# A change to a kernel

A Trainium2 kernel in Tile for eight cores. Each change is traced through the code before it is run; then its result is given, and at the end why.

## The inputs

From the reference program:

~~~python
D_MODEL = 2048
BATCH = 1
SEQ = 256
DEPTH = 2
RET_HEADS = 4
RET_HEAD_DIM = D_MODEL // 8
RET_V_DIM = D_MODEL // 8
RET_W = RET_HEADS * RET_HEAD_DIM
RET_VW = RET_HEADS * RET_V_DIM
RET_CHUNK = 128
ROPE_BASE = 10000.0
LRU_W = D_MODEL // 2
LRU_BLOCKS = 8
LRU_BW = LRU_W // LRU_BLOCKS
LRU_CONV = 4
LRU_C = 8.0
MOBA_HEADS = 16
MOBA_HEAD_DIM = D_MODEL // MOBA_HEADS
MOBA_W = MOBA_HEADS * MOBA_HEAD_DIM
MOBA_BLOCK = 256
MOBA_TOPK = 3
MOBA_QCHUNK = 32
REL_BUCKETS = 32
REL_MAX_DIST = 128
D_FF = 11 * D_MODEL // 4
FFN_CONV = 3
EPS = 1e-6
EV_IN = 3 * RET_W + RET_VW + 2 * LRU_W
EV_CAT = RET_VW + LRU_W
OD_IN = 3 * MOBA_W
kernel_name = "hybrid_retention_rglru_moba_convffn"
_drawn_inputs = setup_float32
def setup_float32(seed: int = 0) -> dict:
    key = jax.random.key(0)
    ks = jax.random.split(key, 24)
    ne = (DEPTH + 1) // 2
    no = DEPTH // 2
    f32 = jnp.float32
    def nrm(k, shape, fan):
        return jax.random.normal(k, shape, f32) * (fan ** -0.5)
    def gain(k, shape):
        return 1.0 + 0.02 * jax.random.normal(k, shape, f32)
    def small(k, shape):
        return 0.01 * jax.random.normal(k, shape, f32)
    u = jax.random.uniform(ks[11], (ne, LRU_W), f32, minval=0.9, maxval=0.999)
    p = u ** (1.0 / LRU_C)
    lam = jnp.log(p) - jnp.log1p(-p)
    return {
        "x": jax.random.normal(ks[0], (BATCH, SEQ, D_MODEL), f32),
        "norm_mix": gain(ks[1], (DEPTH, D_MODEL)),
        "norm_ffn": gain(ks[2], (DEPTH, D_MODEL)),
        "ev_w_in": nrm(ks[3], (ne, D_MODEL, EV_IN), D_MODEL),
        "ret_norm": gain(ks[4], (ne, RET_VW)),
        "lru_conv_w": nrm(ks[5], (ne, LRU_CONV, LRU_W), LRU_CONV),
        "lru_conv_b": small(ks[6], (ne, LRU_W)),
        "lru_w_a": nrm(ks[7], (ne, LRU_BLOCKS, LRU_BW, LRU_BW), LRU_BW),
        "lru_b_a": small(ks[8], (ne, LRU_W)),
        "lru_w_i": nrm(ks[9], (ne, LRU_BLOCKS, LRU_BW, LRU_BW), LRU_BW),
        "lru_b_i": small(ks[10], (ne, LRU_W)),
        "lru_lambda": lam,
        "ev_w_out": nrm(ks[12], (ne, EV_CAT, D_MODEL), EV_CAT),
        "od_w_in": nrm(ks[13], (no, D_MODEL, OD_IN), D_MODEL),
        "q_norm": gain(ks[14], (no, MOBA_HEAD_DIM)),
        "k_norm": gain(ks[15], (no, MOBA_HEAD_DIM)),
        "od_w_out": nrm(ks[16], (no, MOBA_W, D_MODEL), MOBA_W),
        "rel_bias": 0.1 * jax.random.normal(ks[17], (REL_BUCKETS, MOBA_HEADS), f32),
        "ffn_w_up": nrm(ks[18], (DEPTH, D_MODEL, 2 * D_FF), D_MODEL),
        "ffn_conv_w": nrm(ks[19], (DEPTH, FFN_CONV, 2 * D_FF), FFN_CONV),
        "ffn_conv_b": small(ks[20], (DEPTH, 2 * D_FF)),
        "ffn_w_down": nrm(ks[21], (DEPTH, D_FF, D_MODEL), D_FF),
    }
def setup_float32(seed=0):
    import zlib
    import numpy as np
    out = dict(_drawn_inputs(seed))
    spreads = {}
    factors = {'norm_ffn': 2.71,
     'ret_norm': 6.013,
     'lru_conv_b': 2.689,
     'lru_b_a': 64.0,
     'lru_b_i': 54.247,
     'q_norm': 8.0,
     'k_norm': 8.0,
     'rel_bias': 26.333,
     'ffn_conv_b': 5.542}
    for name, (base, spread) in spreads.items():
        noise = np.random.default_rng([zlib.crc32(name.encode()), seed]).standard_normal(out[name].shape)
        drawn = base * np.exp(spread * noise) if base else spread * noise
        out[name] = __import__('jax').numpy.asarray(drawn.astype(out[name].dtype))
    for name, factor in factors.items():
        out[name] = (out[name] * factor).astype(out[name].dtype)
    return out
def setup_inputs():
    return {k: jnp.asarray(v).astype(jnp.bfloat16) for k, v in setup_float32(0).items()}
~~~

## The kernel

This version passes the check below. Parts that the changes do not touch are left out, as marked.

~~~python
import math
import numpy as np
import ml_dtypes
import concourse.bass as bass
from concourse import mybir
BF = mybir.dt.bfloat16
F16 = mybir.dt.float16
F32 = mybir.dt.float32
ALU = mybir.AluOpType
ACT = mybir.ActivationFunctionType
AX = mybir.AxisListType
EPS = 1e-6
# ... lines 13 to 23 left out
def _constants():
# ... lines 25 to 29 left out
    trig = np.ascontiguousarray(np.stack([cos, sin], 1)).astype(np.float16)
# ... lines 31 to 48 left out
def kernel(tc, ins, outs):
# ... lines 50 to 59 left out
    rr_d = nc.dram_tensor("rr_scratch", [2, 384], BF)
    pid = nc.partition_id()
    V, S, P, T, SP = nc.vector, nc.scalar, nc.gpsimd, nc.tensor, nc.sync
    import contextlib
    es = contextlib.ExitStack()
    with es:
        cp = es.enter_context(tc.sbuf_pool(name="const", bufs=1))
        wp = es.enter_context(tc.sbuf_pool(name="wts", bufs=1))
        bp = es.enter_context(tc.sbuf_pool(name="bufs", bufs=1))
        sp = es.enter_context(tc.sbuf_pool(name="work", bufs=2))
        pm = es.enter_context(tc.psum_pool(name="pm", bufs=5))
        pa = es.enter_context(tc.psum_pool(name="pa", bufs=3))
        def ct(shape, dt, name):
            return cp.tile(shape, dt, name=name, tag=name)
        def bt(shape, dt, tag):
# ... lines 75 to 82 stand in the diff
            "rcx": "ssq0 s8 mx sm",
        }.items():
            for nm in names.split():
                groups_[nm] = g_
        nbufs = {"s05": 8, "h05": 4, "h25": 2, "b1k": 6, "b2k": 3, "rcx": 6}
        def wk(shape, dt, tag):
            g_ = groups_.get(tag, tag)
            return sp.tile(shape, dt, name=tag, tag=g_, bufs=nbufs.get(g_, 2))
        def mm_ps(shape, dt=F32):
            return pm.tile(shape, dt, name="mm", tag="mm")
        def ax_ps(shape, dt=F32):
            return pa.tile(shape, dt, name="ax", tag="ax")
        bulk = []
        def bulk_dma(depth=3, **kw):
            ins_ = SP.dma_start(**kw)
            if len(bulk) >= depth:
                tc.add_manual_dep(ins_.ins, bulk[-depth].ins.name,
                                  mybir.DependencyInfo(mybir.DependencyClass.Sync, mybir.DependencyReason.DATA),
                                  reason="pace bulk loads")
            bulk.append(ins_)
            return ins_
        rows = ct([128, 128], BF, "rows")
        V.memset(rows[:], 0.0)
        S.dma_start(out=rows[0:16, :], in_=ins["norm_mix"][0, :].rearrange("(a b) -> a b", b=128))
        xtok = []
        idb = ct([128, 256], BF, "idb")
        S.dma_start(out=idb[:], in_=idb_d[:, :])
# ... lines 110 to 115 left out
        S.dma_start(out=idf[:], in_=idf_d[:, :])
# ... lines 117 to 120 left out
        role, hh = pid % 2, pid // 2
        col0 = [hh * 256 + 1024 * g_ + role * dr for g_, dr in enumerate((4096, 4096, 1024))]
        trig = bt([128, 2, 256], F16, "tabs")
        pcc = ct([128, 257], F32, "pcc")
        lwai = ct([128, 2, 2, 128], BF, "lwai")
        idh = ct([128, 128], F16, "idh")
        xsl = bt([128, 2, 256], BF, "xsl")
        for g_ in range(3):
# ... lines 129 to 160 left out
        for gv in range(2):
# ... lines 162 to 173 left out
        P.dma_start(out=rel[0:32, :], in_=ins["rel_bias"][:, :])
        oneh = wk([33, 384], BF, "pr")
        P.dma_start(out=oneh[:], in_=oneh_d[:, :])
        oneb = ct([128, 385], BF, "oneb")
        V.memset(oneb[:, 0:128], 1.0 / 128)
        V.memset(oneb[:, 128:129], 1.0 / 2048)
        V.memset(oneb[:, 129:257], 1.0 / 256)
        V.memset(oneb[:, 257:385], 1.0)
        epsc = ct([128, 1], F32, "epsc")
        V.memset(epsc[:], EPS)
        cols = ct([128, 128], F32, "cols")
        tp = ax_ps([128, 128], BF)
        T.transpose(tp[:, 0:16], rows[0:16, :], idb[0:16, 0:16])
        V.tensor_copy(cols[:, 0:16], tp[:, 0:16])
        mhalf = ct([128, 4], F32, "mhalf")
        V.memset(mhalf[:], -0.5)
        def rsq(dst, src, w):
# ... lines 191 to 204 stand in the diff
            for hb in range(2):
                ps = mm_ps([128, 8, 128], BF)
                for j in range(8):
                    k = 8 * hb + j
                    T.transpose(ps[:, j, :], xtok[n][:, 128 * k:128 * k + 128], idb[:, 0:128])
                V.tensor_tensor(out=xg[:, 8 * hb:8 * hb + 8, :], in0=ps[:],
                                in1=cols[:, 8 * hb:8 * hb + 8].unsqueeze(2).to_broadcast([128, 8, 128]), op=ALU.mult)
            xg0.append(xg)
            junk = bt([128, 2048], BF, "hr11")
            ssq = wk([128, 1], F32, "ssq0")
            S.activation(out=junk[:], in_=xtok[n][:], func=ACT.Square, scale=1.0 / math.sqrt(2048.0), accum_out=ssq[:])
            S.activation(out=ssq[:], in_=ssq[:], func=ACT.Ln, bias=epsc[:])
            S.activation(out=ssq[:], in_=ssq[:], func=ACT.Exp, scale=-0.5)
            ps = ax_ps([128, 128])
            T.matmul(ps[:], lhsT=ssq[:].to_broadcast([128, 128]), rhs=idf[:], start=True, stop=True)
            rb = wk([128, 128], F32, f"rb{n}")
            S.copy(rb[:], ps[:])
            st0.append(rb)
        def C(j):
            return cols[:, j:j + 1]
        def load_out(src, tag):
            t = wp.tile([128, 16, 256], BF, name=tag, tag="wout")
# ... lines 227 to 244 stand in the diff
            for q in range(4):
                t = wp.tile([128, 2, 6, 256], BF, name=f"wdn{q}", tag=f"wdn{q}")
                for R in range(2):
                    bulk_dma(out=t[:, R, 0:5, :], in_=src[2 * q + R, 0:640, :].rearrange("(j p) c -> p j c", p=128))
                    P.memset(t[64:128, R, 5, :], 0.0)
                    bulk_dma(out=t[0:64, R, 5, :], in_=src[2 * q + R, 640:704, :])
                ts.append(t)
            return ts
        def load_in1():
            src = ins["od_w_in"][0].rearrange("(k p) (g c) -> p k g c", p=128, c=2048)
            ts = []
            for q in range(4):
                t = wp.tile([128, 4, 3, 256], BF, name=f"win1{q}", tag=f"win{q}")
                for g in range(3):
                    bulk_dma(out=t[:, :, g, :], in_=src[:, 4 * q:4 * q + 4, g, bass.ds(pid * 256, 256)])
# ... lines 260 to 266 stand in the diff
            S.activation(out=sq[:], in_=xres[:, n], func=ACT.Square)
            V.tensor_tensor(out=pay[:, 0:256].rearrange("p (a t) -> p a t", a=2), in0=xres[:, n],
                            in1=cols2[:, gcol:gcol + 2].unsqueeze(2).to_broadcast([128, 2, 128]), op=ALU.mult)
            return pay, sq
        def x_send(cc, sem, pre, every):
            pay, sq = pre
            ps = ax_ps([128, 1])
            for j in range(2):
                T.matmul(ps[:], lhsT=sq[:, j, :], rhs=oneb[:, 128:129], start=(j == 0), stop=(j == 1))
            S.copy(pay[:, 256:258].bitcast(F32), ps[:])
            inc = cc.remote_dma_broadcast_einops(every[:].bitcast(F32), pay[:].bitcast(F32), remote_sem=sem, repeat="R p f -> S p R f")
            cc.wait_inc(sem, inc, acquire=[every[:]])
        def adv(g, n=None):
            while n is None or n > 0:
                if next(g, None) is None:
                    return
                n = None if n is None else n - 1
# ... lines 284 to 290 stand in the diff
        hidA = [bt([128, 3, 128], BF, f"hida{n}") for n in range(2)]
        hidB = [bt([128, 3, 128], BF, f"hidb{n}") for n in range(2)]
        for n in range(2):
            V.memset(hidB[n][64:128, 2, :], 0.0)
        usb, last_gelu = [], []
        def ffn_up(l, n, gi, every, st, cc, sems, recv):
            wup = wup_l[l]
            groups = [[0, 5, 1, 6], [2, 7, 3, 8], [4, 9, 10]]
            hs = [hidA[n], hidB[n]]
            grp = groups[gi]
            ps = mm_ps([128, 4, 128])
            for s, ft in enumerate(grp):
                for k in range(16):
# ... lines 304 to 310 stand in the diff
                    V.tensor_tensor(out=usn(n, grp[s:s + w_]), in0=ps[:, s:s + w_, :],
                                    in1=rb[:].unsqueeze(1).to_broadcast([128, w_, 128]), op=ALU.mult)
            cvs = {}
            for s, ft in enumerate(grp):
                c = wk([128, 128], F32, f"cv{s}")
                if ft < 5:
                    wc = [5 * (3 * l + k) + ft for k in range(3)]
                    bc = 66 + 5 * l + ft
                elif ft < 10:
# ... lines 320 to 326 left out
                S.activation(out=c[:], in_=usb[0][:, sl, o + 2:o + 130], func=ACT.Identity,
                             scale=cols2[:, wc[2]:wc[2] + 1], bias=cols2[:, bc:bc + 1])
# ... lines 329 to 343 left out
            if gi == 1 or gi == 2:
                i = gi - 1
                inc = cc.remote_dma_broadcast_einops(recv[i][:], hs[i][:].rearrange("p a t -> p (a t)"), remote_sem=sems[i], repeat="R p f -> S p R f")
                cc.wait_inc(sems[i], inc, acquire=[recv[i][:]])
        slot = {ft: i for i, ft in enumerate([0, 5, 1, 6, 2, 7, 3, 8, 4, 9, 10])}
# ... lines 349 to 351 left out
        def ffn_down(l, recv, ps):
            wdn = wdn_l[l]
            first = True
            for i in range(2):
                for R in range(8):
                    for j in range(3):
                        jj = 3 * i + j
                        last = i == 1 and R == 7 and j == 2
                        for f in range(2):
                            bank_mm(ps[:, f, :], wdn[R // 2][:, R % 2, jj, 128 * f:128 * f + 128],
                                    recv[i][:, R, 128 * j:128 * j + 128], first, last)
                            first = False
# ... lines 364 to 370 stand in the diff
        h_r = [[bt([128, 8, 384], BF, f"hr{n}{i}") for i in range(2)] for n in range(2)]
        es.enter_context(tc.manual_schedule(engines={mybir.EngineType.PE}))
        with tc.collective(replica_groups=GROUPS, sems=12,
                           shared_outs=[t[:] for t in (*cat_r, *lru_r, *x_r, *x2_r, *h_r[0], *h_r[1])]) as cc:
# ... lines 375 to 382 stand in the diff
            state = bt([128, 2, 256], F16, "state")
            lrp = bt([128, 2, 2, 128], F16, "sgp")
            V.memset(lrp[:], 0.0)
# ... lines 386 to 394 stand in the diff
            rbs = [st0[n][:].unsqueeze(1).to_broadcast([128, 2, 128]) for n in range(2)]
            qk = [wk([128, 2, 2, 128], F16, "qk") for n in range(2)]
            xcl, gls, tri = (xg0[i // 2][:, 16 + 4 * (i % 2):20 + 4 * (i % 2), :].rearrange("p (b h) t -> p b (h t)", b=2) for i in range(3))
            project(0, 0)
            cols2 = ct([128, 128], F32, "cols2")
            tp = ax_ps([128, 128], BF)
            T.transpose(tp[:, 0:34], rows[0:34, :], idb[0:34, 0:34])
            V.tensor_copy(cols[:, 16:34], tp[:, 16:34])
            dv = ct([128, 12], F32, "dv")
            V.tensor_scalar(out=dv[:, 0:2], in0=cols[:, 16:18], scalar1=0.5, scalar2=None, op0=ALU.mult)
            lt = ct([128, 8], F32, "lt")
            lam = cols[:, 32:34]
            V.scalar_tensor_tensor(out=lt[:, 0:2], in0=lam, scalar=-1.0, in1=lam, op0=ALU.mult, op1=ALU.max)
            S.activation(out=lt[:, 2:4], in_=lt[:, 0:2], func=ACT.Exp, scale=-1.0)
            S.activation(out=lt[:, 4:6], in_=lt[:, 2:4], func=ACT.Ln, bias=1.0)
            V.tensor_scalar(out=lt[:, 6:8], in0=lam, scalar1=-1.0, scalar2=0.0, op0=ALU.mult, op1=ALU.max)
            V.tensor_tensor(out=lt[:, 4:6], in0=lt[:, 4:6], in1=lt[:, 6:8], op=ALU.add)
            V.tensor_scalar(out=dv[:, 2:4], in0=lt[:, 4:6], scalar1=-4.0, scalar2=None, op0=ALU.mult)
            V.tensor_scalar(out=dv[:, 4:6], in0=lt[:, 4:6], scalar1=4.0, scalar2=None, op0=ALU.mult)
            dgs = bt([128, 14, 128], F16, "bias")
            V.tensor_tensor(out=dgs[:], in0=idf[:].unsqueeze(1).to_broadcast([128, 14, 128]),
# ... lines 416 to 424 stand in the diff
                    o = 128 * n
                    V.tensor_tensor(out=xl[:, :, 3 + o:131 + o], in0=psA[n][:, 0:2, :], in1=rbs[n], op=ALU.mult)
                for n in range(2):
                    o = 128 * n
                    xcp = ax_ps([128, 2, 128])
                    for b in range(2):
                        T.matmul(xcp[:, b, :], lhsT=dgs[:, 8 + b, :], rhs=oneb[:, 257:385], start=True, stop=False)
                        for k in range(4):
                            T.matmul(xcp[:, b, :], lhsT=dgs[:, 2 * k + b, :], rhs=xl[:, b, o + k:o + k + 128], start=False, stop=(k == 3))
# ... lines 434 to 443 left out
                for b in range(2):
                    S.activation(out=aa[:, b, :], in_=trr[:, b, :], func=ACT.Exp, scale=dv[:, 2 + b:3 + b], bias=dv[:, 2 + b:3 + b])
                V.tensor_tensor(out=t1, in0=aa, in1=aa, op=ALU.mult)
                for b in range(2):
                    S.activation(out=tz[:, b, :], in_=trr[:, b, :], func=ACT.Tanh, scale=dv[:, 4 + b:5 + b], bias=dv[:, 4 + b:5 + b])
                V.scalar_tensor_tensor(out=uu, in0=tri, scalar=1.0, in1=xcl, op0=ALU.add, op1=ALU.mult)
                V.scalar_tensor_tensor(out=t1, in0=t1, scalar=1.0, in1=tz, op0=ALU.add, op1=ALU.mult)
                S.activation(out=t1, in_=t1, func=ACT.Sqrt, scale=0.25)
                V.tensor_tensor(out=uu, in0=uu, in1=t1, op=ALU.mult)
                for b in range(2):
                    V.tensor_tensor_scan(out=hst[:, b, :], data0=aa[:, b, :], data1=uu[:, b, :], initial=0.0, op0=ALU.mult, op1=ALU.add)
            for g_ in (1, 2):
                for n in range(2):
# ... lines 457 to 479 stand in the diff
                    V.scalar_tensor_tensor(out=lrp[:, n], in0=hst[:, :, o:o + 128], scalar=0.5, in1=gls[:, :, o:o + 128], op0=ALU.mult, op1=ALU.mult)
            for n in range(2):
                inc = cc.remote_dma_broadcast_einops(lru_r[n][:].bitcast(F32), lrp[:, n].rearrange("p a t -> p (a t)").bitcast(F32),
# ... lines 483 to 550 stand in the diff
            for n in range(2):
                for j in range(2):
                    T.transpose(tp[:, 2 * n + j, :], xsl[:, n, 128 * j:128 * j + 128], idb[:, 0:128])
            V.tensor_copy(xres[:].rearrange("p a b t -> p (a b) t"), tp[:])
            wdn_l[0] = load_down(0)
            win1 = load_in1()
            pso = [mm_ps([128, 2, 128]) for n in range(2)]
            for n in range(2):
                for r in range(4):
                    for b in range(2):
                        for f in range(2):
                            bank_mm(pso[n][:, f, :], wout0[:, 8 + 2 * r + b, 128 * f:128 * f + 128], lru_r[n][:, 2 * r + 1, 128 * b:128 * b + 128],
                                    r == 0 and b == 0 and f == 0, False)
            pre = []
            for n in range(2):
                cr = cat_r[n]
                rn = wk([128, 4, 256], F16, "rn")
                V.tensor_tensor(out=rn[:], in0=cr[:, 0::2, :], in1=cr[:, 1::2, :], op=ALU.mult)
                for k in range(8):
                    for f in range(2):
                        bank_mm(pso[n][:, f, :], wout0[:, k, 128 * f:128 * f + 128], rn[:, k // 2, 128 * (k % 2):128 * (k % 2) + 128], False, k == 7)
                add_res(n, pso[n])
                pre.append(x_pre(n, 90))
            for n in range(2):
                x_send(cc, sem[2 + n], pre[n], x_r[n])
            rps = ax_ps([2, 384])
# ... lines 577 to 586 stand in the diff
            st = [[], []]
            def up(l, n, gi):
                return ffn_up(l, n, gi, x_r[n], st[n], cc, sem[4 + 2 * n:6 + 2 * n], h_r[n])
# ... lines 590 to 606 stand in the diff
            g = ffn_down(0, h_r[1], psd)
            adv(g, 24)
            x_send(cc, sem[8], pre[0], x2_r[0])
            adv(g)
            wdn_l[1] = load_down(1)
            add_res(1, psd)
            pre.append(x_pre(1, 88))
            kT = bt([128, 2, 256], F16, "xl")
            vtok = bt([128, 2, 256], F16, "state")
            att = [{}, {}]
            def in_proj(n):
                ev, a = x2_r[n], att[n]
                a["ps"] = mm_ps([128, 4, 128])
# ... lines 620 to 634 left out
                V.tensor_tensor(out=qs[:], in0=a["ps"][:], in1=a["rb"][:].unsqueeze(1).to_broadcast([128, 4, 128]), op=ALU.mult)
# ... lines 636 to 638 left out
            def qk_norm(n):
                a, o = att[n], 128 * n
                sps = ax_ps([128, 4, 128])
                T.matmul(sps[:].rearrange("p h t -> p (h t)"), lhsT=oneb[:, 0:128], rhs=a["sq"][:].rearrange("p h t -> p (h t)"), start=True, stop=True)
                rq = wk([128, 4, 128], F32, "rq")
                S.activation(out=rq[:], in_=sps[:], func=ACT.Ln, bias=epsc[:])
                S.activation(out=rq[:], in_=rq[:], func=ACT.Exp, scale=-0.5)
                qn = wk([128, 2, 128], F16, "qn")
                qs = a["qs"]
                V.scalar_tensor_tensor(out=qn[:], in0=qs[:, 0:2, :], scalar=dv[:, 6:7], in1=rq[:, 0:2, :], op0=ALU.mult, op1=ALU.mult)
                V.scalar_tensor_tensor(out=kT[:, :, o:o + 128], in0=qs[:, 2:4, :], scalar=cols2[:, 95:96], in1=rq[:, 2:4, :], op0=ALU.mult, op1=ALU.mult)
                a["qn"] = qn
            def scores(n):
# ... lines 652 to 665 left out
                dg2 = wk([128, 2, 128], F16, "dg2")
# ... lines 667 to 669 left out
            def probs(n):
                a = att[n]
                tps2 = ax_ps([128, 2, n + 1, 128])
                for h in range(2):
                    for b in range(n + 1):
                        T.matmul(tps2[:, h, b, :], lhsT=a["pr"][:, h, 128 * b:128 * b + 128], rhs=a["dg2"][:, h, :], start=True, stop=True)
                pT = wk([128, 2, 2, 128], F16, "pT")
                S.copy(pT[:, :, 0:n + 1, :], tps2[:])
                a["pT"] = pT
            def weigh(n):
                a = att[n]
                ops = ax_ps([128, 2, 128])
                for h in range(2):
                    for b in range(n + 1):
                        T.matmul(ops[:, h, :], lhsT=vtok[:, b, 128 * h:128 * h + 128], rhs=a["pT"][:, h, b, :], start=(b == 0), stop=(b == n))
                pay = wk([128, 2, 128], F16, "payc")
                V.tensor_copy(pay[:], ops[:])
                return pay
            def send_att(cc, sem, n, pay):
                inc = cc.remote_dma_broadcast_einops(cat_r[n][:].bitcast(F32), pay[:].rearrange("p h t -> p (h t)").bitcast(F32),
# ... lines 690 to 727 stand in the diff
                cr = cat_r[n]
                for k in range(16):
                    for f in range(2):
                        bank_mm(ps[:, f, :], wout1[:, k, 128 * f:128 * f + 128], cr[:, k // 2, 128 * (k % 2):128 * (k % 2) + 128], k == 0 and f == 0, k == 15)
                        yield 1
            def to_token(n):
                xp = ax_ps([128, 2, 128])
                for j in range(2):
                    T.transpose(xp[:, j, :], xres[:, n, j, :], idf[:])
                S.copy(xtk[:, n].rearrange("p (a f) -> p a f", a=2), xp[:])
            pso = mm_ps([128, 2, 128])
# ... lines 739 to 743 left out
            pre = [x_pre(0, 92)]
            send_att(cc, sem, 1, weigh(1))
            x_send(cc, sem[2], pre[0], x_r[0])
            to_token(0)
            pso = mm_ps([128, 2, 128])
            adv(out_proj(1, pso))
            add_res(1, pso)
            pre.append(x_pre(1, 92))
            st = [[], []]
            def up(l, n, gi):
                return ffn_up(l, n, gi, x_r[n], st[n], cc, sem[4 + 2 * n:6 + 2 * n], h_r[n])
            g = up(1, 0, 0)
            adv(g, 18)
# ... lines 757 to 770 stand in the diff
                wdn = wdn_l[1]
                ps = mm_ps([128, 256])
                first = True
                for i in range(2):
                    for R in range(8):
                        for j in range(3):
                            T.matmul(ps[:], lhsT=h_r[n][i][:, R, 128 * j:128 * j + 128], rhs=wdn[R // 2][:, R % 2, 3 * i + j, :],
                                     start=first, stop=(i == 1 and R == 7 and j == 2))
                            first = False
                fo = wk([128, 256], BF, "fo")
                V.tensor_tensor(out=fo[:], in0=ps[:], in1=xtk[:, n], op=ALU.add)
                inc = cc.remote_dma_broadcast_einops(fin[n][:], fo[:], remote_sem=sem[8 + n], repeat="R p f -> S p R f")
                cc.wait_inc(sem[8 + n], inc, acquire=[fin[n][:]])
                SP.dma_start(out=out[0, 128 * n:128 * n + 128, :], in_=fin[n][:].rearrange("p r f -> p (r f)"))
~~~

## The check

Each version is built for the chip and then run in the instruction-level simulator with its race detector on. The run must end, and the outputs must be finite and agree with the reference within bounds. A version can fail by a data race, a semaphore race, a deadlock, NaN or inf, wrong values, a read of memory that it has not written, or a refusal by the build. The simulator fills memory that was never written with NaN and refuses most reads of bytes that still belong to an earlier tile. Tile gives a tile its slot at its first write; tiles of one tag take their slots in the order in which the code first writes them, while other ready work may be reordered; a deadlock over slots is found when the kernel is built.

## Change 1, to the kernel above

~~~diff
--- before.py
+++ after.py
@@ -75,8 +75,8 @@
             return bp.tile(shape, dt, name=tag, tag=tag)
         groups_ = {}
         for g_, names in {
-            "s05": "cv0 cv1 cv2 cv3 gel vtail xch ta tb th gls gx vt sq2",
-            "h05": "sqx qn dg2 fo",
+            "s05": "cv0 cv1 cv2 cv3 gel vtail xch ta tb th gls gx vt",
+            "h05": "sqx qn dg2 fo sq2",
             "h25": "sT",
             "b1k": "aa tz t1 uu x2 sq4 pr pT kk qx vz rr2 qg",
             "b2k": "qs lg rn tr rq",
@@ -191,14 +191,12 @@
             tmp = wk([128, w], F32, "mx")
             V.tensor_scalar(out=tmp[:], in0=src, scalar1=EPS, scalar2=None, op0=ALU.add)
             P.tensor_tensor(out=dst, in0=tmp[:], in1=mhalf[:, 0:w], op=ALU.pow)
-        def rstd_bc(ssq_col, tag):
-            rc = wk([128, 1], F32, "rc" + tag[-1])
-            rsq(rc[:], ssq_col, 1)
+        def rstd_bc(rc, tag):
             ps = ax_ps([128, 128])
             T.matmul(ps[:], lhsT=rc[:].to_broadcast([128, 128]), rhs=idf[:], start=True, stop=True)
             rb = wk([128, 128], F32, "rb" + tag[-1])
             S.copy(rb[:], ps[:])
-            return rc, rb
+            return rb
         xg0, st0 = [], []
         for n in range(2):
             xg = wp.tile([128, 24, 128], F16, name=f"xg{n}", tag=f"wdn{2 + n}")
@@ -227,18 +225,22 @@
             for q in range(4):
                 bulk_dma(out=t[:, 4 * q:4 * q + 4, :], in_=src[512 * q:512 * q + 512, :].rearrange("(k p) c -> p k c", p=128))
             return t
-        def load_up(l):
+        def load_up(l, parts=(0, 1, 2), after=None, depth=3):
             src = ins["ffn_w_up"][l]
-            ts = [wp.tile([128, 4, 1408], BF, name=f"wup{q}", tag=f"wup{q}") for q in range(4)]
+            if 0 in parts:
+                wup_l[l] = [wp.tile([128, 4, 1408], BF, name=f"wup{q}", tag=f"wup{q}") for q in range(4)]
+            ts = wup_l[l]
             vs = [src[512 * q:512 * q + 512, :].rearrange("(k p) c -> p k c", p=128) for q in range(4)]
-            for c0, cn in ((0, 256), (256, 384)):
+            for part in parts:
+                c0, cn, step, base_ = ((0, 256, 640, 0), (256, 384, 640, 256), (640, 64, 64, 1280))[part]
                 for q in range(4):
                     for gv in range(2):
-                        bulk_dma(out=ts[q][:, :, 640 * gv + c0:640 * gv + c0 + cn], in_=vs[q][:, :, bass.ds(pid * 704 + 5632 * gv + c0, cn)])
-            for q in range(4):
-                for gv in range(2):
-                    bulk_dma(out=ts[q][:, :, 1280 + 64 * gv:1344 + 64 * gv], in_=vs[q][:, :, bass.ds(pid * 704 + 5632 * gv + 640, 64)])
-            return ts
+                        i_ = bulk_dma(depth, out=ts[q][:, :, base_ + step * gv:base_ + step * gv + cn],
+                                      in_=vs[q][:, :, bass.ds(pid * 704 + 5632 * gv + c0, cn)])
+                        if after is not None:
+                            tc.add_manual_dep(i_.ins, after.ins.name, mybir.DependencyInfo(mybir.DependencyClass.Sync, mybir.DependencyReason.DATA),
+                                              reason="exchanges first")
+                            after = None
         def load_down(l):
             src = ins["ffn_w_down"][l].rearrange("(R q) c -> R q c", q=704)
             ts = []
@@ -260,7 +262,8 @@
                 ts.append(t)
             return ts
         wout0 = load_out(ins["ev_w_out"][0], "wout0")
-        wup_0 = load_up(0)
+        wup_l, wdn_l = {}, {}
+        load_up(0, (0,))
         def x_pre(n, gcol):
             pay = wk([128, 258], F16, "payx")
             sq = wk([128, 2, 128], BF, "sqx")
@@ -284,7 +287,9 @@
         def x_stats(every, tag):
             s8 = wk([128, 1], F32, "s8")
             V.tensor_reduce(out=s8[:], in_=every[:, :, 256:258].bitcast(F32).rearrange("p r o -> p (r o)"), op=ALU.add, axis=AX.X)
-            return rstd_bc(s8[:], tag)
+            rc = wk([128, 1], F32, "rc" + tag[-1])
+            rsq(rc[:], s8[:], 1)
+            return rc
         def bank_mm(ps, lhsT, rhs, first, last):
             T.matmul(ps, lhsT=lhsT, rhs=rhs, start=first, stop=last, skip_group_check=True)
         lru_r = [bt([128, 8, 256], F16, t) for t in ("us", "sgr1")]
@@ -304,7 +309,7 @@
                     bank_mm(ps[:, s, :], wup[k // 4][:, k % 4, 128 * ft:128 * ft + 128],
                             every[:, k // 2, 128 * (k % 2):128 * (k % 2) + 128], k == 0, k == 15)
                     yield 1
-            rb = st[1]
+            rb = st[0]
             for s, ft in enumerate(grp):
                 if s % 2 == 0:
                     w_ = min(2, len(grp) - s)
@@ -364,7 +369,6 @@
                             yield 1
         def add_res(n, ps):
             V.tensor_tensor(out=xres[:, n], in0=ps[:], in1=xres[:, n], op=ALU.add)
-        wup_l, wdn_l = {0: wup_0}, {}
         cat_r = [bt([128, 8, 256], F16, f"catr{n}") for n in range(2)]
         x_r = [bt([128, 8, 258], F16, f"xr{n}") for n in range(2)]
         x2_r = [bt([128, 8, 258], F16, f"x2r{n}") for n in range(2)]
@@ -375,8 +379,9 @@
             sem = cc.sems
             psA, psB = [], []
             for n in range(2):
-                psA.append(mm_ps([128, 4, 128]))
+                psA.append(mm_ps([128, 2, 128]))
                 psB.append(mm_ps([128, 2, 128]))
+            psC = mm_ps([128, 4, 128])
             xl = bt([128, 2, 3 + 256], F16, "xl")
             V.memset(xl[:, :, 0:3], 0.0)
             hst = bt([128, 2, 256], F32, "hst")
@@ -386,9 +391,9 @@
             def project(n, g_):
                 for k in range(16):
                     for s in range(2):
-                        dst = psB[n][:, s, :] if g_ == 2 else psA[n][:, 2 * g_ + s, :]
+                        dst = (psA[n][:, s, :], psB[n][:, s, :], psC[:, 2 * n + s, :])[g_]
                         bank_mm(dst, w0[k][:, 256 * g_ + 128 * s:256 * g_ + 128 * s + 128], xg0[n][:, k, :],
-                                k == 0 and s == 0 and g_ != 1, k == 15)
+                                k == 0 and s == 0 and not (g_ == 2 and n == 1), k == 15)
             big = [wp.tile([128, 6, 256], F32, name=f"mix{q}", tag=f"wdn{q}") for q in range(2)]
             aa, tz, t1 = (big[0][:, 2 * i:2 * i + 2, :] for i in range(3))
             uu, trr, x2 = (big[1][:, 2 * i:2 * i + 2, :] for i in range(3))
@@ -416,9 +421,20 @@
                             in1=cols[:, 18:32].unsqueeze(2).to_broadcast([128, 14, 128]), op=ALU.mult)
             project(1, 0)
             qg = [wk([128, 2, 2, 128], F16, "qg") for n in range(2)]
+            ta = [wk([128, 2, 128], F16, "ta") for n in range(2)]
+            tb = [wk([128, 2, 128], F16, "tb") for n in range(2)]
+            def evac_rotate(n, i, ps):
+                o = 128 * n
+                V.tensor_tensor(out=qg[n][:, i], in0=ps, in1=rbs[n], op=ALU.mult)
+                cb2 = trig[:, 0, o:o + 128].unsqueeze(1).to_broadcast([128, 2, 128])
+                sb2 = trig[:, 1, o:o + 128].unsqueeze(1).to_broadcast([128, 2, 128])
+                V.tensor_tensor(out=ta[n][:], in0=qg[n][:, i], in1=cb2, op=ALU.mult)
+                V.tensor_tensor(out=tb[n][:], in0=qg[n][:, i], in1=sb2, op=ALU.mult)
+                V.tensor_tensor(out=qk[n][:, i, 0, :], in0=ta[n][:, 0], in1=tb[n][:, 1], op=ALU.subtract)
+                V.tensor_tensor(out=qk[n][:, i, 1, :], in0=ta[n][:, 1], in1=tb[n][:, 0], op=ALU.add)
             with tc.If(role == 0) as cmp:
                 for n in range(2):
-                    V.tensor_tensor(out=qg[n][:, 0], in0=psA[n][:, 0:2, :], in1=rbs[n], op=ALU.mult)
+                    evac_rotate(n, 0, psA[n][:])
             with cmp.Else():
                 S.preload_act_table_set("exp_and_others")
                 for n in range(2):
@@ -457,23 +473,18 @@
                     project(n, g_)
             with tc.If(role == 0) as cmp:
                 for n in range(2):
-                    o = 128 * n
-                    V.tensor_tensor(out=qg[n][:, 1], in0=psA[n][:, 2:4, :], in1=rbs[n], op=ALU.mult)
-                    cb2 = trig[:, 0, o:o + 128].unsqueeze(1).to_broadcast([128, 2, 128])
-                    sb2 = trig[:, 1, o:o + 128].unsqueeze(1).to_broadcast([128, 2, 128])
-                    ta, tb = wk([128, 2, 128], F16, "ta"), wk([128, 2, 128], F16, "tb")
-                    for d in range(2):
-                        V.tensor_tensor(out=ta[:], in0=qg[n][:, :, d, :], in1=cb2, op=ALU.mult)
-                        V.tensor_tensor(out=tb[:], in0=qg[n][:, :, 1 - d, :], in1=sb2, op=ALU.mult)
-                        V.tensor_tensor(out=qk[n][:, :, d, :], in0=ta[:], in1=tb[:], op=(ALU.add if d else ALU.subtract))
+                    evac_rotate(n, 1, psB[n][:])
             with cmp.Else():
                 S.preload_act_table_set("exp_and_others")
                 for n in range(2):
                     o = 128 * n
-                    V.tensor_tensor(out=gls[:, :, o:o + 128], in0=psA[n][:, 2:4, :], in1=rbs[n], op=ALU.mult)
+                    V.tensor_tensor(out=gls[:, :, o:o + 128], in0=psB[n][:], in1=rbs[n], op=ALU.mult)
                 S.activation(out=x2, in_=gls, func=ACT.Square, scale=math.sqrt(0.044715))
                 V.scalar_tensor_tensor(out=x2, in0=x2, scalar=1.0, in1=gls, op0=ALU.add, op1=ALU.mult)
                 S.activation(out=x2, in_=x2, func=ACT.Tanh, scale=math.sqrt(2.0 / math.pi))
+                for n in range(2):
+                    V.tensor_tensor(out=ta[n][:], in0=psC[:, 2 * n:2 * n + 2, :], in1=rbs[n], op=ALU.mult)
+                    S.activation(out=tb[n][:], in_=ta[n][:], func=ACT.Tanh, scale=0.5)
                 V.scalar_tensor_tensor(out=gls, in0=x2, scalar=1.0, in1=gls, op0=ALU.add, op1=ALU.mult)
                 for n in range(2):
                     o = 128 * n
@@ -483,68 +494,95 @@
                                                      remote_sem=sem[10 + n], repeat="R p f -> S p R f")
                 cc.wait_inc(sem[10 + n], inc, acquire=[lru_r[n][:]])
             pays = [wk([128, 2, 128], F16, "payc") for n in range(2)]
-            for n in range(2):
-                with tc.If(role == 0) as cmp:
-                    S.preload_act_table_set("natural_log_exp_and_others")
-                    vf = wk([128, 2, 128], F16, "gx")
-                    V.tensor_tensor(out=vf[:], in0=psB[n][:], in1=rbs[n], op=ALU.mult)
+            def send_cat(n):
+                inc = cc.remote_dma_broadcast_einops(cat_r[n][:].bitcast(F32), pays[n][:].rearrange("p a t -> p (a t)").bitcast(F32),
+                                                     remote_sem=sem[n], repeat="R p f -> S p R f")
+                cc.wait_inc(sem[n], inc, acquire=[cat_r[n][:]])
+            def silu_out(n):
+                V.scalar_tensor_tensor(out=pays[n][:], in0=tb[n][:], scalar=1.0, in1=ta[n][:], op0=ALU.add, op1=ALU.mult)
+            def mean_sq(sqr):
+                msb = ax_ps([128, 128])
+                for j in range(2):
+                    T.matmul(msb[:], lhsT=oneb[:, 129:257], rhs=sqr[:, j, :], start=(j == 0), stop=(j == 1))
+                return msb
+            def ret_out(n, ret, rr2):
+                for e in range(2):
+                    V.scalar_tensor_tensor(out=pays[n][:, e, :], in0=ret[:, e, :], scalar=dv[:, e:e + 1], in1=rr2[:], op0=ALU.mult, op1=ALU.mult)
+            ret1 = mm_ps([128, 2, 128])
+            qx = wk([128, 2, 128], F16, "qx")
+            with tc.If(role == 0) as cmp:
+                S.preload_act_table_set("natural_log_exp_and_others")
+                vf = [wk([128, 2, 128], F16, "gx") for n in range(2)]
+                vt = [wk([128, 2, 128], F16, "vt") for n in range(2)]
+                sT = [wk([128, 128], F16, "sT") for n in range(2)]
+                def values(n):
+                    V.tensor_tensor(out=vf[n][:], in0=psC[:, 2 * n:2 * n + 2, :], in1=rbs[n], op=ALU.mult)
+                def value_rows(n):
+                    vp = ax_ps([128, 2, 128], F16)
+                    for j in range(2):
+                        T.transpose(vp[:, j, :], vf[n][:, j, :], idh[:])
+                    return vp
+                def chunk_scores(n):
                     sc = ax_ps([128, 128])
                     for j in range(2):
                         T.matmul(sc[:], lhsT=qk[n][:, 1, j, :], rhs=qk[n][:, 0, j, :], start=(j == 0), stop=(j == 1))
-                    sT = wk([128, 128], F16, "sT")
-                    V.tensor_tensor(out=sT[:], in0=sc[:], in1=pcc[:, 0:128], op=ALU.mult)
-                    if n == 0:
-                        kt = ax_ps([128, 2, 128], F16)
-                        for j in range(2):
-                            T.transpose(kt[:, j, :], qk[0][:, 1, j, :], idh[:])
-                        kk = wk([128, 2, 128], F16, "kk")
-                        S.copy(kk[:], kt[:])
-                    else:
-                        qx = wk([128, 2, 128], F16, "qx")
-                        V.tensor_tensor(out=qx[:], in0=qk[1][:, 0], in1=pcc[:, 128:256].unsqueeze(1).to_broadcast([128, 2, 128]), op=ALU.mult)
-                    vp = ax_ps([128, 2, 128], F16)
+                    return sc
+                values(0)
+                vp = value_rows(0)
+                V.tensor_copy(vt[0][:], vp[:])
+                values(1)
+                kt = ax_ps([128, 2, 128], F16)
+                for j in range(2):
+                    T.transpose(kt[:, j, :], qk[0][:, 1, j, :], idh[:])
+                kk = wk([128, 2, 128], F16, "kk")
+                S.copy(kk[:], kt[:])
+                sc = chunk_scores(0)
+                V.tensor_tensor(out=sT[0][:], in0=sc[:], in1=pcc[:, 0:128], op=ALU.mult)
+                vz = wk([128, 256], F16, "vz")
+                V.tensor_scalar(out=vz[:], in0=vt[0][:].rearrange("p a t -> p (a t)"), scalar1=pcc[:, 256:257], scalar2=None, op0=ALU.mult)
+                vp = value_rows(1)
+                V.tensor_copy(vt[1][:], vp[:])
+                ret = ax_ps([128, 2, 128])
+                for e in range(2):
+                    bank_mm(ret[:, e, :], vt[0][:, e, :], sT[0][:], e == 0, True)
+                sqr = wk([128, 2, 128], BF, "sq2")
+                S.activation(out=sqr[:], in_=ret[:], func=ACT.Square)
+                sc = chunk_scores(1)
+                V.tensor_tensor(out=sT[1][:], in0=sc[:], in1=pcc[:, 0:128], op=ALU.mult)
+                sps2 = ax_ps([128, 2, 256])
+                for j in range(2):
+                    T.matmul(sps2[:, j, :], lhsT=kk[:, j, :], rhs=vz[:], start=True, stop=True)
+                S.copy(state[:], sps2[:])
+                V.tensor_tensor(out=qx[:], in0=qk[1][:, 0], in1=pcc[:, 128:256].unsqueeze(1).to_broadcast([128, 2, 128]), op=ALU.mult)
+                msb = mean_sq(sqr)
+                rr2 = wk([128, 128], F32, "rr2")
+                S.activation(out=rr2[:], in_=msb[:], func=ACT.Ln, bias=epsc[:])
+                S.activation(out=rr2[:], in_=rr2[:], func=ACT.Exp, scale=-0.5)
+                for e in range(2):
+                    bank_mm(ret1[:, e, :], vt[1][:, e, :], sT[1][:], e == 0, False)
+                ret_out(0, ret, rr2)
+            with cmp.Else():
+                silu_out(0)
+            send_cat(0)
+            with tc.If(role == 0) as cmp:
+                for e in range(2):
                     for j in range(2):
-                        T.transpose(vp[:, j, :], vf[:, j, :], idh[:])
-                    vt = wk([128, 2, 128], F16, "vt")
-                    V.tensor_copy(vt[:], vp[:])
-                    ret = ax_ps([128, 2, 128])
-                    for e in range(2):
-                        bank_mm(ret[:, e, :], vt[:, e, :], sT[:], e == 0, n == 0)
-                    if n == 1:
-                        for e in range(2):
-                            for j in range(2):
-                                bank_mm(ret[:, e, :], state[:, j, 128 * e:128 * e + 128], qx[:, j, :], False, j == 1)
-                    sqr = wk([128, 2, 128], BF, "sq2")
-                    S.activation(out=sqr[:], in_=ret[:], func=ACT.Square)
-                    if n == 0:
-                        vz = wk([128, 256], F16, "vz")
-                        V.tensor_scalar(out=vz[:], in0=vt[:].rearrange("p a t -> p (a t)"), scalar1=pcc[:, 256:257], scalar2=None, op0=ALU.mult)
-                        sps2 = ax_ps([128, 2, 256])
-                        for j in range(2):
-                            T.matmul(sps2[:, j, :], lhsT=kk[:, j, :], rhs=vz[:], start=True, stop=True)
-                    msb = ax_ps([128, 128])
-                    for j in range(2):
-                        T.matmul(msb[:], lhsT=oneb[:, 129:257], rhs=sqr[:, j, :], start=(j == 0), stop=(j == 1))
-                    rr2 = wk([128, 128], F32, "rr2")
-                    S.activation(out=rr2[:], in_=msb[:], func=ACT.Ln, bias=epsc[:])
-                    S.activation(out=rr2[:], in_=rr2[:], func=ACT.Exp, scale=-0.5)
-                    if n == 0:
-                        S.copy(state[:], sps2[:])
-                    for e in range(2):
-                        V.scalar_tensor_tensor(out=pays[n][:, e, :], in0=ret[:, e, :], scalar=dv[:, e:e + 1], in1=rr2[:], op0=ALU.mult, op1=ALU.mult)
-                with cmp.Else():
-                    S.preload_act_table_set("exp_and_others")
-                    gg = wk([128, 2, 128], F16, "ta")
-                    V.tensor_tensor(out=gg[:], in0=psB[n][:], in1=rbs[n], op=ALU.mult)
-                    th = wk([128, 2, 128], F16, "tb")
-                    S.activation(out=th[:], in_=gg[:], func=ACT.Tanh, scale=0.5)
-                    V.scalar_tensor_tensor(out=pays[n][:], in0=th[:], scalar=1.0, in1=gg[:], op0=ALU.add, op1=ALU.mult)
-                inc = cc.remote_dma_broadcast_einops(cat_r[n][:].bitcast(F32), pays[n][:].rearrange("p a t -> p (a t)").bitcast(F32),
-                                                     remote_sem=sem[n], repeat="R p f -> S p R f")
-                cc.wait_inc(sem[n], inc, acquire=[cat_r[n][:]])
+                        bank_mm(ret1[:, e, :], state[:, j, 128 * e:128 * e + 128], qx[:, j, :], False, j == 1)
+                sqr = wk([128, 2, 128], BF, "sq2")
+                S.activation(out=sqr[:], in_=ret1[:], func=ACT.Square)
+                msb = mean_sq(sqr)
+                me = wk([128, 128], F32, "rr2")
+                V.tensor_scalar(out=me[:], in0=msb[:], scalar1=EPS, scalar2=None, op0=ALU.add)
+                rr2 = wk([128, 128], F32, "rr2")
+                P.tensor_tensor(out=rr2[:], in0=me[:], in1=mhalf[:, 0:1].to_broadcast([128, 128]), op=ALU.pow)
+                ret_out(1, ret1, rr2)
+            with cmp.Else():
+                silu_out(1)
+            send_cat(1)
             tp = ax_ps([128, 128], BF)
             T.transpose(tp[:, 0:96], rows2[0:96, :], idb[0:96, 0:96])
-            V.tensor_copy(cols2[:, 0:96], tp[:, 0:96])
+            gate = V.tensor_copy(cols2[:, 0:96], tp[:, 0:96])
+            load_up(0, (1, 2), gate, 2)
             V.tensor_scalar(out=dv[:, 6:7], in0=cols2[:, 94:95], scalar1=128.0 ** -0.5, scalar2=None, op0=ALU.mult)
             xres = bt([128, 2, 2, 128], F32, "xres")
             tp = ax_ps([128, 4, 128], BF)
@@ -577,10 +615,8 @@
             T.matmul(rps[:], lhsT=rel[:], rhs=oneh[:], start=True, stop=True)
             rrs = wk([2, 384], BF, "pr")
             V.tensor_copy(rrs[:], rps[:])
-            SP.dma_start(out=rr_d[:, :], in_=rrs[:])
+            S.dma_start(out=rr_d[:, :], in_=rrs[:])
             U = bt([128, 2, 256], BF, "xsl")
-            base = rr_d[:, :]
-            SP.dma_start(out=U[:], in_=bass.AP(base.tensor, 0, [[1, 128], [384, 2], [1, 256]]))
             wout1 = load_out(ins["od_w_out"][0], "wout1")
             usb.append(bt([128, 11, 258], F16, "us"))
             V.memset(usb[0][:, :, 0:2], 0.0)
@@ -590,17 +626,24 @@
             for n in range(2):
                 g = up(0, n, 0)
                 adv(g, 24)
-                st[n].extend(x_stats(x_r[n], f"f{n}"))
+                st[n].append(rstd_bc(x_stats(x_r[n], f"f{n}"), f"f{n}"))
                 adv(g)
             for n in range(2):
                 for gi in (1, 2):
                     adv(up(0, n, gi))
-            wup_l[1] = load_up(1)
+                if n == 0:
+                    base = rr_d[:, :]
+                    S.dma_start(out=U[:], in_=bass.AP(base.tensor, 0, [[1, 128], [384, 2], [1, 256]]))
+            load_up(1)
             pre = []
             psd = mm_ps([128, 2, 128])
             adv(ffn_down(0, h_r[0], psd))
             add_res(0, psd)
             pre.append(x_pre(0, 88))
+            tps = ax_ps([128, 2, 256])
+            T.matmul(tps[:].rearrange("p h j -> p (h j)"), lhsT=idb[:, 128:256], rhs=U[:].rearrange("p h j -> p (h j)"), start=True, stop=True)
+            bias = bt([128, 2, 256], F32, "bias")
+            V.tensor_copy(bias[:], tps[:])
             with tc.issue_after(last_gelu[0].ins):
                 S.preload_act_table_set("natural_log_exp_and_others")
             psd = mm_ps([128, 2, 128])
@@ -690,38 +733,33 @@
                                                      remote_sem=sem[n], repeat="R p f -> S p R f")
                 cc.wait_inc(sem[n], inc, acquire=[cat_r[n][:]])
             g = in_proj(0)
+            adv(g, 12)
+            x_send(cc, sem[9], pre[1], x2_r[1])
             adv(g, 24)
-            x_send(cc, sem[9], pre[1], x2_r[1])
-            adv(g, 16)
-            att[0]["rc"], att[0]["rb"] = x_stats(x2_r[0], "m0")
-            adv(g, 24)
+            att[0]["rc"] = x_stats(x2_r[0], "m0")
+            att[0]["rb"] = rstd_bc(att[0]["rc"], "m0")
+            adv(g, 28)
             qk_scale(0)
             adv(g, 24)
             qk_norm(0)
+            att[1]["rc"] = x_stats(x2_r[1], "m1")
             adv(g)
             g = in_proj(1)
-            adv(g, 26)
-            tps = ax_ps([128, 2, 256])
-            T.matmul(tps[:].rearrange("p h j -> p (h j)"), lhsT=idb[:, 128:256], rhs=U[:].rearrange("p h j -> p (h j)"), start=True, stop=True)
-            bias = bt([128, 2, 256], F32, "bias")
-            V.tensor_copy(bias[:], tps[:])
-            adv(g, 4)
+            adv(g, 24)
+            att[1]["rb"] = rstd_bc(att[1]["rc"], "m1")
+            adv(g, 8)
             scores(0)
-            adv(g, 10)
-            att[1]["rc"], att[1]["rb"] = x_stats(x2_r[1], "m1")
-            adv(g, 24)
+            adv(g, 32)
             qk_scale(1)
-            adv(g, 6)
-            probs(0)
+            adv(g, 12)
         fin = [bt([128, 8, 256], BF, t) for t in ("sgr1", "fin1")]
         with tc.collective(replica_groups=GROUPS, sems=10,
                            shared_outs=[t[:] for t in (*cat_r, *x_r, *h_r[0], *h_r[1], *fin)]) as cc:
             sem = cc.sems
-            adv(g, 8)
+            probs(0)
+            adv(g)
+            qk_norm(1)
             send_att(cc, sem, 0, weigh(0))
-            adv(g, 10)
-            qk_norm(1)
-            adv(g)
             scores(1)
             xtk = bt([128, 2, 256], F32, "hst")
             def out_proj(n, ps):
@@ -757,14 +795,17 @@
             x_send(cc, sem[3], pre[1], x_r[1])
             to_token(1)
             adv(g, 6)
-            st[0].extend(x_stats(x_r[0], "f0"))
+            st[0].append(rstd_bc(x_stats(x_r[0], "f0"), "f0"))
             adv(g)
             for gi in (1, 2):
-                adv(up(1, 0, gi))
-            g = up(1, 1, 0)
-            adv(g, 24)
-            st[1].extend(x_stats(x_r[1], "f1"))
-            adv(g)
+                if gi == 2:
+                    rc1 = x_stats(x_r[1], "f1")
+                g = up(1, 0, gi)
+                adv(g, 24)
+                if gi == 2:
+                    st[1].append(rstd_bc(rc1, "f1"))
+                adv(g)
+            adv(up(1, 1, 0))
             for gi in (1, 2):
                 adv(up(1, 1, gi))
             for n in range(2):
~~~

### Trace

1. Hunks, in order.
- Tags: `sq2` moves from `s05` (8 slots of 512 B) to `h05` (4 slots).
- `rstd_bc` takes a finished `rc` and returns only `rb`; `x_stats` returns `rc`; `ffn_up` reads `st[0]`.
- `load_up` is split into parts with `after` and `depth`; `wup_l, wdn_l` are created earlier.
- PSUM: `psA`, `psB` become [128,2,128], and a new `psC` [128,4,128] holds group 2 of both chunks; `project` gets a new destination and start rule.
- `ta`, `tb` become two long-lived tiles each; `evac_rotate` rotates q and k separately.
- Role 1's tanh gate moves into the second If.
- The retention block becomes two Ifs with `ret1` and `qx` crossing them, a GpSimd `pow`, and `send_cat` on `sem[n]`.
- `gate` holds back `load_up(0, (1, 2))`.
- `rr_d` and `U` DMAs move to the ACT queue; `bias` is built earlier.
- Attention pieces are reordered across the collective boundary, and second-layer FFN pieces inside the second collective.

2. `load_up` columns. Part 0: base 0, step 640 gives 0:256 and 640:896. Part 1: base 256, width 384 gives 256:640 and 896:1280. Part 2: base 1280, step 64 gives 1280:1344 and 1344:1408. The union is all 1408 columns, and the sources use offsets 0, 256 and 640 as in the removed loops. The second call takes `ts = wup_l[l]`, set by the first call, and `wup_l` exists before it. `load_up(1)` has 0 in its default parts, so it makes new tiles.

3. Does any matmul read `wup` before parts 1 and 2 are written? They are traced at `gate`, before the first `up(0, n, 0)`, so the reads carry ordinary dependencies. Only the first gated DMA gets the `after` edge; with depth 2 the second waits on the last part-0 DMA. That loosens pacing alone. Could SP be stuck? `gate` needs the `tp` transpose, which follows the retention matmuls on PE, and none of these needs an SP load traced after it.

4. PSUM starts. `k == 0 and s == 0 and not (g_ == 2 and n == 1)`: psA0, psA1, psB0, psB1 each start once, at k=0, s=0. For psC, `project(0, 2)` at k=0, s=0 clears the bank's bits; s=1 then overwrites columns 128-255. `project(1, 2)` writes columns 256-511 with no start, where bits are still clear, so k=0 overwrites and k=1..15 add. The Trainium skill's PSUM page names this idiom: the first matmul in the bank clears, and later groups on disjoint columns do not. The order holds because PE is under `manual_schedule` and the loop puts n=0 first.

5. Banks: `pm` has 5, `pa` 3, eight in all. psA0, psA1, psB0, psB1, psC fill `pm`; the xg0 transposes finished before. `ret1` is the sixth: psA is last read in the first If, either by `evac_rotate` or by the `xl` evacuation, so a bank is free when `ret1` is first written.

6. `pa` in the retention If: vp, kt, sc take three slots. The second vp follows the copy to `vt[0]`; ret follows the `kk` copy; the second sc follows `sT[0]`; sps2 follows `vt[1]`. Then ret, sc, sps2 are live and `msb` waits for the `sT[1]` multiply, which needs only that sc and `pcc`. No circle.

7. `ret1` accumulation: e=0 starts and clears, e=1 overwrites, then the second If adds `state` times `qx` with start False. Does anything clear its bits in between? `msb` and others sit in other banks, and `ret1` holds its own until `ret_out(1)`. Both `qx` and `state` are written in the first role-0 branch, so the second role-0 branch reads written bytes.

8. Rotation: `ta` = [q0c, q1c], `tb` = [q0s, q1s]; the outputs are ta0 − tb1 and ta1 + tb0, equal to the removed q0c − q1s and q1c + q0s. i=0 uses psA, i=1 uses psB, matching groups 0 and 1. Role 1's `gls` reads psB and its gate psC, after both `project(n, 2)` calls.

9. `s05` slots: ta0, tb0 last until `silu_out(0)` and ta1, tb1 until `silu_out(1)`. Role 0 adds vf0, vt0, vf1, vt1, giving 8 of 8, which moving `sq2` away permits. The lines between 434 and 443 are left out, so any `s05` tile there cannot be counted; it has four free slots before gx is first written. `h05` gets two `sq2`, well inside 4.

10. `b1k` slots: `oneh` lives until `rps`; qg0 and qg1 end with `evac_rotate(n, 1)`. Afterwards kk, vz, qx, rr2 plus `oneh` make 5 of 6. In the second If, `me` and the new rr2 come after kk and vz are released. It fits.

11. GpSimd `pow`: `me` is SBUF, written by VectorE from PSUM; `mhalf` and `rr2` are SBUF. GpSimd never touches PSUM here, as the skill's PSUM rules demand. The value is (mean+EPS)^−0.5, the same as Ln/Exp. `ret_out` has a single PSUM tensor input.

12. ACT tables: role 1's tanh is after that branch's `S.preload_act_table_set("exp_and_others")`; role 0's Ln and Exp follow the natural-log preload. Square in the second If is on no special set.

13. Sends: `send_cat(0)` uses `sem[0]` after both branches wrote `pays[0]`; `send_cat(1)` uses `sem[1]`. Each semaphore has one increment set and one `wait_inc` per collective.

14. Is U read before `rr_d` lands? DMAs on one queue are not ordered in completion, so the wait must come from tracking. The reading AP is built on `base.tensor`, the same DRAM handle that `S.dma_start(out=rr_d[:, :], ...)` writes, and Tile records that read-after-write. The last element is 127+384+255 = 766 of 768. U's tag `xsl` was released by the transposes into `tp`; `dgs`, the earlier `bias` tile, is dead too. `tps` follows U, and `scores(0)` follows `bias`.

15. Name flow: `st[n].append(rstd_bc(...))` lands after 24 of 64 yields, before `rb = st[0]` runs. For layer 1, `rc1` is made before `up(1, 0, 2)` and appended at yield 24, before `up(1, 1, 0)`. Its source `x_r[1]` was sent earlier by every core, so VectorE's wait cannot close a cross-core circle.

16. Attention yields: chunk 0 gives 12+24+28 = 64 before `qk_scale(0)`, as 24+16+24 did. Chunk 1 gives 24+8+32 = 64 before `qk_scale(1)`. Both `att` entries have `rc` and `rb` by then. `adv(g)` completes before `qk_norm(1)`; `weigh(0)` follows `probs(0)`. The `b2k` writers printed keep their order.

17. Weighing: no fault is found. The riskiest new access is the startless n=1 write into psC, closed by the start at `project(0, 2)` and the fixed PE order. The residual doubt is `s05` pressure in unseen lines. The forecast is that the version passes.

Verdict before the run: it passes the check (chance of passing: 86 in 100).

### Result

The version passed the check.

## Why change 1 passed

A near version deadlocked:

~~~text
concourse.bass_interp.DeadlockException: Deadlock detected!
Tile us_918 (needed by I-919, InstMemset from kernel.py::622) is waiting for a slot of tag 'us' (without tag= or offset=, a tile's tag is its name) of pool 'bufs' (bufs=1); all of that tag's slots are held by us_274.
Tile gx_661 (needed by I-649, BassTileConditionalBlock from kernel.py::513) is waiting for a slot of tag 's05' of pool 'work' (bufs=8); only 4 of that tag's slots are held (by ta_394, ta_395, tb_396, tb_397), but this control-flow block can't start until as many are free as its body uses.
If the tiles on a line above must be live at the same time, raise bufs= for their tag or give some of them another tag.
[cut]
~~~

From that version to this one:

~~~diff
--- before.py
+++ after.py
@@ -76,6 +76,6 @@
         groups_ = {}
         for g_, names in {
-            "s05": "cv0 cv1 cv2 cv3 gel vtail xch ta tb th gls gx vt sq2",
-            "h05": "sqx qn dg2 fo",
+            "s05": "cv0 cv1 cv2 cv3 gel vtail xch ta tb th gls gx vt",
+            "h05": "sqx qn dg2 fo sq2",
             "h25": "sT",
             "b1k": "aa tz t1 uu x2 sq4 pr pT kk qx vz rr2 qg",
~~~

The easiest place to break was the slot count of `s05`, which has 8 slots. This change keeps `ta` and `tb` alive for both chunks, four tiles, chunk 0's until `silu_out(0)` and chunk 1's until `silu_out(1)`. The first role-0 block of the retention stage writes two `vf` (tag `gx`) and two `vt`, which makes exactly 8. Moving `sq2` to `"h05": "sqx qn dg2 fo sq2"` keeps a ninth need out of that block.

The near version differs only in that name: there `sq2` still belongs to `s05`. Its message says that tile gx_661 waits with only 4 slots held, "by ta_394, ta_395, tb_396, tb_397", because the "control-flow block can't start until as many are free as its body uses". Four are free; two `gx`, two `vt` and one `sq2` make five in the body. The rule comes from the message: this control-flow block can't start until as many are free as its body uses. `ta` and `tb` cannot be released first, since `silu_out` reads them in this block's Else arm and in the next block's. The line about `us` is likely the same stall seen further on, as `us_274` backs a receive buffer whose reads come after the block. That deadlock is found at the build, so nothing reaches a chip.

The trace in hindsight. The forecast was right. Step 9 decided it: four `ta`/`tb` plus four `vf`/`vt` give "8 of 8, which moving `sq2` away permits". Its count matches the message, though it did not state that a conditional block needs all its slots before it starts.

Step 1 has a slip: `psB` had the shape [128,2,128] already, and only `psA` shrank to it. Step 14 holds: `dgs` is dead, and the transposes into `tp` are the last printed reads of the old `xsl` tile.

Step 9 left the lines after `xcp` uncounted, and step 16 the inside of `in_proj`; the pass settles both doubts.

To carry over. When tiles are made to live across a conditional block, add the tiles held from outside to the further tiles of the same tag that the block's body uses, and compare with `bufs`: with the sum within `bufs`, the tag has enough free slots for the block to start. A tag with nothing held from outside may still be reused inside the body, as the eight `ax` tiles of that block do in three slots.
